# A change to a kernel

A Trainium2 kernel in raw Bass. Each change is traced through the code before it is run; then its result is given, and at the end why.

## The inputs

From the reference program:

~~~python
D_MODEL = 2048
BATCH = 1
SEQ = 256
DEPTH = 1
CHUNK = 64
HEAD_DIM = 128
N_MIX_HEADS = D_MODEL // HEAD_DIM
SB_HEADS = N_MIX_HEADS // 2
RET_HEADS = N_MIX_HEADS - SB_HEADS
SB_WIDTH = SB_HEADS * HEAD_DIM
RET_WIDTH = RET_HEADS * HEAD_DIM
MIX_WIDTH = SB_WIDTH + RET_WIDTH
IN_WIDTH = 3 * SB_WIDTH + 4 * RET_WIDTH
Q_BLOCK = 128
ROPE_THETA = 10000.0
PEER_HEADS = 8
PEER_KEYS = 128
PEER_EXPERTS = PEER_KEYS * PEER_KEYS
PEER_KEY_DIM = 256
PEER_HALF = PEER_KEY_DIM // 2
PEER_TOPK = 16
PEER_TOKEN_BLOCK = 128
LN_EPS = 1e-5
NORM_EPS = 1e-6
DEEPNORM_ALPHA = (2.0 * DEPTH) ** 0.25
DEEPNORM_BETA = (8.0 * DEPTH) ** -0.25
kernel_name = 'hybrid_sb_retention_peer_block'
_drawn_inputs = setup_inputs
def setup_inputs(seed: int = 0) -> dict:
    key = jax.random.key(seed)
    ks = jax.random.split(key, 14)
    f32 = jnp.float32
    def nrm(k, shape, scale):
        return scale * jax.random.normal(k, shape, f32)
    return {
        'x': jax.random.normal(ks[0], (BATCH, SEQ, D_MODEL), f32),
        'w_in': nrm(ks[1], (DEPTH, D_MODEL, IN_WIDTH), D_MODEL ** -0.5),
        'sb_norm_w': 1.0 + nrm(ks[2], (DEPTH, SB_WIDTH), 0.02),
        'ret_norm_w': 1.0 + nrm(ks[3], (DEPTH, RET_WIDTH), 0.02),
        'w_out': nrm(ks[4], (DEPTH, MIX_WIDTH, D_MODEL), DEEPNORM_BETA * MIX_WIDTH ** -0.5),
        'ln1_w': 1.0 + nrm(ks[5], (DEPTH, D_MODEL), 0.02),
        'ln1_b': nrm(ks[6], (DEPTH, D_MODEL), 0.02),
        'w_pq': nrm(ks[7], (DEPTH, D_MODEL, PEER_HEADS * PEER_KEY_DIM), D_MODEL ** -0.5),
        'sub_keys': nrm(ks[8], (DEPTH, PEER_HEADS, 2, PEER_KEYS, PEER_HALF), PEER_HALF ** -0.5),
        'expert_u': nrm(ks[9], (DEPTH, PEER_EXPERTS, D_MODEL), D_MODEL ** -0.5),
        'expert_v': nrm(ks[10], (DEPTH, PEER_EXPERTS, D_MODEL), DEEPNORM_BETA),
        'ln2_w': 1.0 + nrm(ks[11], (DEPTH, D_MODEL), 0.02),
        'ln2_b': nrm(ks[12], (DEPTH, D_MODEL), 0.02),
    }
def setup_inputs(seed=0):
    import zlib
    import numpy as np
    out = dict(_drawn_inputs(seed))
    spreads = {}
    factors = {'ret_norm_w': 3.145, 'ln2_w': 8.46, 'ln2_b': 8.457, 'sb_norm_w': 2.842}
    for name, (base, spread) in spreads.items():
        noise = np.random.default_rng([zlib.crc32(name.encode()), seed]).standard_normal(out[name].shape)
        drawn = base * np.exp(spread * noise) if base else spread * noise
        out[name] = __import__('jax').numpy.asarray(drawn.astype(out[name].dtype))
    for name, factor in factors.items():
        out[name] = (out[name] * factor).astype(out[name].dtype)
    return out
~~~

## The kernel

This version passes the check below. Parts that the changes do not touch are left out, as marked.

~~~python
from contextlib import ExitStack
import numpy as np
import concourse.bass as bass
from concourse import mybir
P = 128
SEQ, D = 256, 2048
TB = SEQ // P
KT = D // P
HD = 128
SBH, RTH = 8, 8
INW = 3 * SBH * HD + 4 * RTH * HD
CHUNK = 64
PH, PKEYS, TOPK = 8, 128, 16
SETS = 2 * PH
EXPERTS = PKEYS * PKEYS
NT = EXPERTS // P
COLS = 512
# ... lines 18 to 22 left out
G_IN, G_OUT, G_PQ = INW // COLS, D // COLS, D // COLS
# ... lines 24 to 26 left out
Q_V = Q_U + NT * 4
RAWS, SPLITS = 4, 4
PAIRS = NT // 2
PAIRS_A = 26
SOFT = TB * PH
PICKS = PAIRS_A
GATE0 = PICKS + 2
# ... lines 34 to 36 left out
AT_TURN, AT_Z, AT_SUMS, AT_VALUES = 2, 4, 9, 13
GATES = SEQ // 4
LATE = 2 * PAIRS_A - 1
AT_MIX0, AT_MIX1 = 24, 11
HALF = KT // 2
ROWS = 4
DMA1, DMA4 = 16, 16 * ROWS
# ... lines 44 to 50 stand in the diff
        base = 16512
        def at(name, shape, dt, offset):
            return nc.alloc_sbuf_tensor_at(name, [P, *shape], dt, offset=offset)
        A_HI, A_LO = base, base + 16384
# ... lines 55 to 60 stand in the diff
        split_hi = at("split_hi", [SPLITS, COLS], f32r, SPL)
        split_lo = at("split_lo", [SPLITS, COLS], f32r, SPL + 8192)
        small = at("small", [2, P], f32, KEEP)
        picks_t = at("picks_t", [3, SEQ], f32, KEEP + 1024)
# ... lines 65 to 73 stand in the diff
        proj = at("proj", [TB, INW], f32, W0)
        x_nat = at("x_nat", [TB, D], f32, W0 + 57344)
        mixed = at("mixed", [TB, D], f32, W0 + 73728)
        x1_cols = at("x1_cols", [TB, D], f32, W0 + 73728)
        cst = at("cst", [4608], f32, W0 + 90112)
        norm_w = at("norm_w", [D], f32, W0 + 108544)
        qk_t = at("qk_t", [2, 2, SEQ], f32, W0 + 116736)
# ... lines 81 to 90 left out
        q_t = at("q_t", [KT, SEQ], f32, W0 + 32768)
# ... lines 92 to 98 left out
        pos_u = at("pos_u", [TB * PH, TOPK], u32, T0 + 5120)
        pos_f = at("pos_f", [2, TB * PH, TOPK], f32, T0 + 6144)
        pos_i = at("pos_i", [2, TB * PH, TOPK], u32, T0 + 8192)
# ... lines 102 to 107 left out
        head_i = at("head_i", [2, 2, TOPK], u32, W0 + 92160)
        head_b = at("head_b", [2, TOPK], f32, W0 + 92416)
        head_p = at("head_p", [2, TOPK], u32, W0 + 92544)
# ... lines 111 to 114 left out
        ps = ctx.enter_context(nc.psum_tensor("ps", [P, 8, COLS], f32))
        x1_dram = nc.dram_tensor("x1_dram", (P, TB, D), f32, kind="Internal").ap()
        ident, iota = small[:, 0, :], small[:, 1, :]
# ... lines 118 to 135 left out
        score_free = sem("score_free")
# ... lines 137 to 154 left out
        picks_turned, picks_ready = sem("picks_turned"), sem("picks_ready")
        dist_ready, hot_ready, weighted, gate_ready, gates_free = (
            sem(n) for n in ("dist_ready", "hot_ready", "weighted", "gate_ready", "gates_free"))
        ranked, set_staged, set_kept = sem("ranked"), sem("set_staged"), sem("set_kept")
        ones_ready, late_used = sem("ones_ready"), sem("late_used")
# ... lines 160 to 169 left out
        MEAN, VAR, RSTD, NHALF, SHIFT, BN = 0, 16, 48, 80, 112, 160
        class Chain:
            def __init__(self, eng, s):
                self.eng, self.sem, self.n = eng, s, 0
            def step(self, instruction):
                self.n += 1
                instruction.then_inc(self.sem, 1)
                self.eng.wait_ge(self.sem, self.n)
            def add(self, instruction):
                self.n += 1
                instruction.then_inc(self.sem, 1)
# ... lines 181 to 198 left out
        def _(sp):
            def dense(view, first_q, g, wait, col=None):
# ... lines 201 to 223 left out
            def u_half(i, k):
                j = i * 2 + k // 2
                for r in range(ROWS):
                    sp.dma_start(raw[32 * r:32 * r + 32, k, :, :].rearrange("p a (b d) -> p (a b) d", b=2),
                                 u_rows[k % 2, r, :, bass.ds(j * 4, 4), :]).then_inc(raw_ready[k], 16)
            def u_pair(i):
                for k in range(RAWS):
                    sp.wait_ge(dve_turned, turned_at(k, i - 1))
                    u_half(i, k)
            def v_half(j, hf, slot):
                sp.dma_start(raw[:, slot, :, :].rearrange("p a b -> p (a b)"),
                             v_v[bass.ds(j * P, P), hf * 1024:hf * 1024 + 1024]).then_inc(raw_ready[slot], 16)
# ... lines 236 to 295 left out
        def _(pe):
            pe.sem_inc(split_free, SPLITS)
            def turn(fill, sources):
                if fill >= 4:
                    pe.wait_ge(turn_done, fill - 3)
                for i, s in enumerate(sources):
                    last = nc.tensor.transpose(ps[:, 4 + fill % 4, i * P:(i + 1) * P], s, ident)
                last.then_inc(turned, 1)
# ... lines 304 to 307 left out
            def dense(g, parity, after=None):
                pe.wait_ge(acc_free, g + 1)
                for k in range(KT):
                    pe.wait_ge(lo_ready, g * KT + (k + 1))
                    for b in range(TB):
                        c = slice(b * P, (b + 1) * P)
                        last = three(ps[:, 2 * parity + b, :], act_hi[:, k, c], act_lo[:, k, c],
                                     split_hi[:, k % SPLITS, :], split_lo[:, k % SPLITS, :], k == 0, k == KT - 1)
                    last.then_inc(split_free, 1)
# ... lines 317 to 328 left out
            def sb_head(it):
                def after(k):
                    if k == AT_TURN:
                        pe.wait_ge(staged, it + 1)
                        pe.wait_ge(qk_out, it)
                        for n in range(4):
                            last = nc.tensor.transpose(ps[:, 4, n * P:(n + 1) * P], stage[:, n // 2, n % 2, :], ident)
                        last.then_inc(qk_turned, 1)
# ... lines 337 to 363 left out
            def rt_cols(it, kind):
                first = (3 * SBH + kind * RTH + it) * HD
                return slice(first, first + HD)
            def turn_qk(it):
                pe.wait_ge(qk_out, SBH)
                pe.wait_ge(q_out, it)
                for n in range(4):
                    last = nc.tensor.transpose(ps[:, 4, n * P:(n + 1) * P], proj[:, n % 2, rt_cols(it, n // 2)], ident)
                last.then_inc(qk_turned, 1)
            def z_product(it):
# ... lines 374 to 378 left out
                nc.tensor.matmul(ps[:, 5, 256:384], qk_t[:, p, 1, P:SEQ], qk_t[:, p, 0, P:SEQ],
# ... lines 380 to 389 left out
            def turn_mixed(kind, f):
                b, col = f // 2, (kind * HALF + f % 2 * 4) * P
                pe.wait_ge(sb_ready, (b + 1) * SBH) if kind == 0 else pe.wait_ge(mixed_ready, b + 1)
                turn(F_MIX + 4 * kind + f, [mixed[:, b, col + i * P:col + (i + 1) * P] for i in range(4)])
            def rt_heads(first):
                def after(k):
                    n, it = first + k, (first + k) // 2
# ... lines 397 to 408 left out
            def out_half(pair, kind, after=None):
                for s in range(2):
                    if kind == 0:
                        pe.wait_ge(acc_free, G_IN + 2 * pair + s + 1)
                    for kk in range(HALF):
                        k, n = kind * HALF + kk, s * HALF + kk
                        pe.wait_ge(lo_ready, Q_OUT + (2 * pair + kind) * 2 * HALF + n + 1)
                        for b in range(TB):
                            c = slice(b * P, (b + 1) * P)
                            last = three(ps[:, 2 * s + b, :], act_hi[:, k, c], act_lo[:, k, c],
                                         split_hi[:, n % SPLITS, :], split_lo[:, n % SPLITS, :], k == 0, k == KT - 1)
                        last.then_inc(split_free, 1)
# ... lines 421 to 432 left out
            for f in range(4):
                for i in range(4):
                    last = nc.tensor.transpose(ps[:, 4 + f, i * P:(i + 1) * P], keys_nat[:, 4 * f + i, :], ident)
                last.then_inc(keys_turned, 1)
# ... lines 437 to 450 left out
            first = G_IN + G_OUT
            dense(first, 0, second_half)
            dense(first + 1, 1)
            with pe.Fori(1, G_PQ // 2) as i:
                for s in range(2):
                    dense(i * 2 + (first + s), s)
# ... lines 457 to 460 left out
            for f in range(8):
                if f >= 2:
                    pe.wait_ge(sc_out, f - 1)
                for i in range(4):
                    s, b = f % 4 * 4 + i, f // 4
                    last = nc.tensor.matmul(ps[:, 2 + f % 2, i * P:(i + 1) * P], q_t[:, s, b * P:(b + 1) * P],
                                            keys_t[:, s, :], start=True, stop=True)
                last.then_inc(sc_ready, 1)
            def score_pair(pair, after=None):
                for q in range(8):
                    if q % 4 == 0:
                        pe.wait_ge(score_free, pair * 2 + (q // 4 + 1))
                    pe.wait_ge(lo_ready, pair * 8 + (Q_U + q + 1))
                    for i in range(4):
                        last = three(ps[:, q // 4, 0:SEQ], split_hi[:, q % SPLITS, i * P:(i + 1) * P],
                                     split_lo[:, q % SPLITS, i * P:(i + 1) * P], act_hi[:, q % 4 * 4 + i, :],
                                     act_lo[:, q % 4 * 4 + i, :], q % 4 == 0 and i == 0, q % 4 == 3 and i == 3)
                    last.then_inc(split_free, 1)
                    if after:
                        after(q)
# ... lines 481 to 506 stand in the diff
                score_pair(i)
            score_pair(PAIRS - 1)
            def value_tile(n0, t, first, last_tile):
                pe.wait_ge(w_lo, (n0 // 4 + t + 1) if isinstance(n0, int) else n0 // 4 + (t + 1))
# ... lines 511 to 516 stand in the diff
                        last = three(ps[:, b * 4 + q % 4, :], whalf_hi[:, t, c], whalf_lo[:, t, c],
                                     split_hi[:, q % SPLITS, :], split_lo[:, q % SPLITS, :], first, last_tile)
                    last.then_inc(split_free, 1)
            def value_pair(n0, first):
                for t in range(2):
                    value_tile(n0, t, first and t == 0, False)
            pe.wait_ge(gates_free, GATES + 2)
            value_pair(0, True)
            with pe.Fori(1, NT // 2 - 1) as i:
                value_pair(i * 8, False)
            value_tile(NT * 4 - 8, 0, False, False)
            pe.wait_ge(w_lo, NT)
            pe.wait_ge(lo_ready, Q_V + NT * 4)
            for b in range(TB):
                c = slice(b * P, (b + 1) * P)
                for q in range(4):
                    last = three(ps[:, b * 4 + q, :], whalf_hi[:, 1, c], whalf_lo[:, 1, c], split_hi[:, q, :],
                                 split_lo[:, q, :], False, True)
                last.then_inc(values_ready, 1)
        @block.scalar
        def _(act):
            chain = Chain(act, a_chain)
# ... lines 539 to 549 left out
            def dense_group(g, parity, evacuate, after=None, by_rows=False):
# ... lines 551 to 555 left out
                if evacuate:
                    evacuate(g, parity)
# ... lines 558 to 563 left out
            def turned_hi(first, begin=0, end=8):
                for f in range(first + begin, first + end):
                    act.wait_ge(turned, f + 1)
                    fb, k = fill_place(f - first)
# ... lines 568 to 573 left out
            def to_proj(stride, first):
                def evacuate(g, parity):
                    act.wait_ge(split_free, g * KT + (KT + SPLITS))
                    nc.scalar.activation(proj[:, :, bass.ds(g * (stride * COLS) + first * COLS, COLS)],
                                         ps[:, 2 * parity:2 * parity + 2, :], ACT.Copy).then_inc(acc_free, 1)
# ... lines 579 to 582 left out
            def sb_head(it):
                def after(q):
# ... lines 585 to 593 left out
                    if q == AT_Z + 5:
                        act.wait_ge(soft_abs, it + 1)
                        nc.scalar.activation(soft_l[:, :], soft_l[:, :], ACT.Exp, scale=-1.0).then_inc(soft_exp, 1)
                    if q == AT_Z + 6:
                        act.wait_ge(soft_exp, it + 1)
                        nc.scalar.activation(soft_l[:, :], soft_l[:, :], ACT.Ln, bias=1.0).then_inc(soft_ready, 1)
# ... lines 600 to 603 left out
                    if q == AT_VALUES + 4:
                        act.wait_ge(o_ready, it + 1)
                        nc.scalar.activation(mixed[:, :, bass.ds(it * HD, HD)],
# ... lines 607 to 626 left out
            def rt_heads(first):
                def after(q):
                    n, it = first + q - 4, (first + q - 4) // 2
# ... lines 630 to 655 left out
            def scale_last(n, buf):
                act.wait_ge(shift_ready, n + 1)
                part = x_piece(buf, 3)
                nc.scalar.activation(part, part, ACT.Identity, scale=stats[:, RSTD + TB - 1:RSTD + TB],
                                     bias=stats[:, SHIFT:SHIFT + 1]).then_inc(last_scaled, 1)
# ... lines 661 to 665 left out
            def to_q(g, parity):
                n = g - G_IN - G_OUT
                act.wait_ge(split_free, g * KT + KT + SPLITS)
                nc.scalar.activation(q_nat[:, :, n * COLS:(n + 1) * COLS], ps[:, 2 * parity:2 * parity + 2, :],
# ... lines 670 to 675 left out
            to_q(g, g % 2)
            def split_u(pair, q, part_a):
                act.wait_ge(dve_turned, turned_at(q // 2, pair))
                act.wait_ge(split_free, pair * 8 + (Q_U + q + 1))
                src = u_cols[:, q // 2, q % 2, :] if part_a else ps[:, 4 + q % 4, :]
                nc.scalar.activation(split_hi[:, q % SPLITS, :], src, ACT.Copy).then_inc(hi_ready, 1)
# ... lines 682 to 689 stand in the diff
            def hot_rows(n, parity):
                act.wait_ge(dist_ready, n + 1)
# ... lines 692 to 698 stand in the diff
                    act.wait_ge(ranked, n - 1)
                nc.scalar.activation(head_s[:, s, :, :], sc3[:, bass.ds(n * 2, 2), :], ACT.Copy
                                     ).then_inc(set_staged, 1)
            def keep_set(n, s):
                act.wait_ge(ranked, n + 1)
                nc.scalar.activation(idx_f[:, bass.ds(n, 1), :, :].rearrange("p a c k -> p (a c) k"), head_i[:, s, :, :],
                                     ACT.Copy)
                nc.scalar.activation(best[:, bass.ds(n, 1), :].rearrange("p a k -> p (a k)"), head_b[:, s, :], ACT.Copy)
                nc.scalar.activation(pos_u[:, bass.ds(n, 1), :].rearrange("p a k -> p (a k)"), head_p[:, s, :],
                                     ACT.Copy).then_inc(set_kept, 1)
            def u_pair(pair, part_a, next_a, late_tiles=(), groups=None, kept=None, staged_set=None):
                for q in range(4, 8):
                    split_u(pair, q, part_a)
                gelu(pair, 0, 0 in late_tiles)
                if kept is not None:
                    keep_set(*kept)
                if staged_set is not None:
                    stage_set(*staged_set)
                split_u(pair + 1, 0, next_a)
                if groups is not None:
                    hot_rows(groups, 0)
                for q in range(1, 4):
                    split_u(pair + 1, q, next_a)
                gelu(pair, 1, 1 in late_tiles)
                if groups is not None:
                    hot_rows(groups + 1, 1)
            act.wait_ge(x1_out, 16)
            act.sem_inc(late_used, 2)
# ... lines 727 to 738 left out
            u_pair(0, True, True)
            with act.Fori(0, PH - 1) as i:
                u_pair(i * 2 + 1, True, True, kept=(i * 2, 0), staged_set=(i * 2 + 2, 0))
                u_pair(i * 2 + 2, True, True, kept=(i * 2 + 1, 1), staged_set=(i * 2 + 3, 1))
            u_pair(SOFT - 1, True, True, kept=(SOFT - 2, 0))
            u_pair(SOFT, True, True, kept=(SOFT - 1, 1))
            with act.Fori(SOFT + 1, PAIRS_A - 6) as i:
                u_pair(i, True, True)
# ... lines 747 to 749 left out
            with act.Fori(PAIRS_A - 6, PAIRS_A - 1) as i:
                u_pair(i, True, True)
            u_pair(PAIRS_A - 1, True, False, (1,))
            u_pair(PICKS, False, False, (0, 1))
            with act.Fori(GATE0 - 1, GATE0 - 1 + GATES // 2) as i:
                u_pair(i, False, False, (0, 1), i * 2 - (2 * GATE0 - 2))
            with act.Fori(GATE0 - 1 + GATES // 2, PAIRS - 1) as i:
                u_pair(i, False, False, (0, 1))
            for q in range(4, 8):
                split_u(PAIRS - 1, q, False)
            def split_w(n, t, static=False):
                act.wait_ge(split_free, n + (Q_V + SPLITS + 4 * t - 4) if static or t > 0 else n + (Q_V + SPLITS - 4))
                nc.scalar.activation(whalf_hi[:, t % 2, :],
                                     wexp[:, bass.ds(n // 4 + t, 1), :].rearrange("p a t -> p (a t)"), ACT.Copy
                                     ).then_inc(w_hi, 1)
            act.wait_ge(gates_free, GATES + 2)
# ... lines 766 to 771 left out
            act.wait_ge(late_used, NT - LATE + 2)
            with act.Fori(0, NT // 2 - 1) as i:
# ... lines 774 to 779 left out
            n = NT * 4 - 8
# ... lines 781 to 785 left out
        def _(dve):
            chain = Chain(dve, v_chain)
            vec = nc.vector
            def split(n, q):
                dve.wait_ge(hi_ready, n + (q + 1))
                vec.tensor_tensor(split_lo[:, q % SPLITS, :], raw[:, q // 2, q % 2, :],
                                  split_hi[:, q % SPLITS, :].bitcast(f32), ALU.subtract).then_inc(lo_ready, 1)
# ... lines 793 to 797 left out
            def turned_lo(first, order, begin=0, end=8):
                for f in range(first + begin, first + end):
                    dve.wait_ge(turn_hi, order * 8 + f - first + 1)
                    fb, k = fill_place(f - first)
                    vec.tensor_tensor(act_lo[:, k:k + 4, fb * P:(fb + 1) * P],
                                      ps[:, 4 + f % 4, :].rearrange("p (k t) -> p k t", k=4),
                                      act_hi[:, k:k + 4, fb * P:(fb + 1) * P].bitcast(f32), ALU.subtract
# ... lines 805 to 810 left out
            def sb_head(it):
                def after(q):
                    if q == AT_Z + 4:
                        dve.wait_ge(soft_abs, it + 1)
                        vec.tensor_tensor(z_sb[:, :], ps[:, 5, 0:384], masked, ALU.subtract).then_inc(z_masked, 1)
                    if q == AT_Z + 7:
# ... lines 817 to 819 left out
                        vec.scalar_tensor_tensor(out=soft_p[:, :], in0=z_sb[:, :], scalar=0.0, in1=soft_l[:, :],
                                                 op0=ALU.max, op1=ALU.add).then_inc(soft_max, 1)
                        dve.wait_ge(soft_max, it + 1)
                        vec.tensor_tensor(soft_p[:, :], soft_p[:, :], causal, ALU.mult).then_inc(spm_ready, 1)
                    if q == AT_SUMS + 4:
                        dve.wait_ge(c_ready, it + 1)
                        vec.tensor_tensor(soft_p[:, :], z_sb[:, :], ps[:, 6, 0:384], ALU.subtract).then_inc(la_ready, 1)
# ... lines 827 to 840 left out
            def decayed(it):
# ... lines 842 to 844 left out
                vec.tensor_tensor(soft_a[:, p, :], ps[:, 5, 0:384], decay[:, it, :], ALU.mult).then_inc(a_ready, 1)
            def sb_variances():
# ... lines 847 to 850 left out
                dve.wait_ge(v_chain, chain.n)
# ... lines 852 to 856 left out
            def sb_norm(b, h):
                dve.wait_ge(rstd_ready, 1)
                r, cols = RSTD + SBH * b + h, slice(h * HD, h * HD + HD)
                vec.scalar_tensor_tensor(out=mixed[:, b, cols], in0=mixed[:, b, cols], scalar=stats[:, r:r + 1],
                                         in1=norm_w[:, cols], op0=ALU.mult, op1=ALU.mult).then_inc(sb_ready, 1)
# ... lines 862 to 869 left out
            def head_variances():
                dve.wait_ge(v_chain, chain.n)
                for it in range(RTH):
                    head_moments(it)
                dve.wait_ge(v_chain, chain.n)
                vec.tensor_scalar(stats[:, VAR:VAR + TB * RTH].rearrange("p (b h) -> p b h", b=TB),
                                  moments[:, :, :, 1], NORM_EPS, None, ALU.add).then_inc(var_ready, 1)
            NORM_STEPS = TB * 5
            def norm_step(step):
                b, part = (step // 4, step % 4) if step < TB * 4 else (step - TB * 4, 4)
# ... lines 880 to 887 left out
                else:
                    dve.wait_ge(v_chain, chain.n)
# ... lines 890 to 893 left out
            def mixed_lo(kind, f):
                dve.wait_ge(turn_hi, HALF + 4 * kind + f + 1)
                k = kind * HALF + f % 2 * 4
                part = act_hi[:, k:k + 4, f // 2 * P:(f // 2 + 1) * P]
                vec.tensor_tensor(act_lo[:, k:k + 4, f // 2 * P:(f // 2 + 1) * P],
                                  ps[:, 4 + f, :].rearrange("p (k t) -> p k t", k=4), part.bitcast(f32),
                                  ALU.subtract).then_inc(turn_done, 1)
# ... lines 901 to 930 left out
            def residual(g):
                dve.wait_ge(split_free, Q_OUT + g // 2 * 4 * HALF + (3 + g % 2) * HALF + SPLITS)
                s, part = g % 2, x_nat[:, :, g * COLS:(g + 1) * COLS]
                vec.scalar_tensor_tensor(out=part, in0=part, scalar=ALPHA, in1=ps[:, 2 * s:2 * s + 2, :],
                                         op0=ALU.mult, op1=ALU.add).then_inc(acc_free, 1)
# ... lines 936 to 945 left out
            def row_stats(n):
                for b in range(TB):
                    chain.add(vec.bn_aggr(stats[:, MEAN + 2 * b:MEAN + 2 * b + 2], stats[:, BN + 24 * b:BN + 24 * b + 24]))
                dve.wait_ge(v_chain, chain.n)
# ... lines 950 to 952 left out
                last = MEAN + 2 * (TB - 1)
# ... lines 954 to 956 left out
            def norm_piece(buf, w, b_, n, turned_cols=False):
                blk, cols, part = n % 2, slice(n // 2 * 1024, n // 2 * 1024 + 1024), x_piece(buf, n)
# ... lines 959 to 961 left out
                if turned_cols:
                    for r in range(ROWS):
                        some = slice(256 * r, 256 * r + 256)
                        last = vec.scalar_tensor_tensor(out=strided(x_piece(x1_cols, n))[:, r, :, :],
# ... lines 966 to 968 left out
                                                        op0=ALU.mult, op1=ALU.add)
                    return last
                return vec.scalar_tensor_tensor(out=part, in0=part, scalar=stats[:, RSTD + blk:RSTD + blk + 1],
                                                in1=b_[:, cols], op0=ALU.mult, op1=ALU.add)
# ... lines 973 to 992 left out
            def split_u(pair, q):
                dve.wait_ge(hi_ready, pair * 8 + (Q_U + q + 1))
                vec.tensor_tensor(split_lo[:, q % SPLITS, :], ps[:, 4 + q % 4, :],
                                  split_hi[:, q % SPLITS, :].bitcast(f32), ALU.subtract).then_inc(lo_ready, 1)
            def turn_u(pair, k, part_a=False):
                dve.wait_ge(raw_ready[k], pair * DMA4 + (U_RAW + DMA4))
                if part_a:
                    if not (isinstance(pair, int) and pair == 0):
                        dve.wait_ge(lo_ready, pair * 8 + (Q_U + 2 * k - 6))
                    dst = u_cols[:, k, :, :]
                else:
                    if not (isinstance(pair, int) and pair == PAIRS_A and k < 2):
                        dve.wait_ge(lo_ready, pair * 8 + (Q_U + 2 * k - 2))
                    dst = ps[:, 4 + k % 2 * 2:6 + k % 2 * 2, :]
                vec.transpose(dst.rearrange("p a (c g i) -> p g (a c) i", g=4, i=32),
# ... lines 1008 to 1014 left out
            class LoopChain:
                def __init__(self, i, first, steps):
                    self.i, self.first, self.steps, self.n = i, first, steps, 0
                def add(self, instruction):
                    self.n += 1
                    instruction.then_inc(v_chain, 1)
                    return self.n
                def until(self, n):
                    dve.wait_ge(v_chain, self.i * self.steps + (self.first + n))
# ... lines 1024 to 1030 left out
            c0 = chain.n
            def rank_set(lc, n, s):
# ... lines 1033 to 1040 left out
                top = [lc.add(vec.max(top_v[:, c, 0:8], cols[c])) for c in range(2)]
                left = []
                for c in range(2):
                    lc.until(top[c])
                    lc.add(vec.max_index(head_i[:, s, c, 0:8], top_v[:, c, 0:8], cols[c]))
                    left.append(lc.add(vec.match_replace(half_rest[c], top_v[:, c, 0:8], cols[c], LOWEST)))
                low = []
                for c in range(2):
                    lc.until(left[c])
                    low.append(lc.add(vec.max(top_v[:, c, 8:16], half_rest[c])))
                turn_u(n + 1, 1, True)
                lc.until(low[1])
                sums = lc.add(vec.tensor_tensor(cand[:, :, :], top_v[:, 0, :].unsqueeze(2).to_broadcast([P, TOPK, TOPK]),
                                                top_v[:, 1, :].unsqueeze(1).to_broadcast([P, TOPK, TOPK]), ALU.add))
                for c in range(2):
                    lc.add(vec.max_index(head_i[:, s, c, 8:16], top_v[:, c, 8:16], half_rest[c]))
                lc.until(sums)
                first = lc.add(vec.max(head_b[:, s, 0:8], pairs))
                turn_u(n + 1, 2, True)
                lc.until(first)
                lc.add(vec.max_index(head_p[:, s, 0:8], head_b[:, s, 0:8], pairs))
                rest_of = lc.add(vec.match_replace(rest[:, :], head_b[:, s, 0:8], pairs, LOWEST))
                lc.until(rest_of)
                second = lc.add(vec.max(head_b[:, s, 8:16], rest[:, :]))
# ... lines 1065 to 1067 left out
            with dve.Fori(0, PH) as i:
                lc = LoopChain(i, c0, TOP_STEPS)
                for s in range(2):
                    rank_set(lc, i * 2 + s, s)
                assert lc.n == TOP_STEPS, lc.n
            chain.n += PH * TOP_STEPS
# ... lines 1074 to 1085 stand in the diff
                    split_turn(pair, k)
                    if k == 2:
                        if groups is not None:
                            dve.wait_ge(gates_free, groups + 2)
                        late_tile(pair, -1)
                if groups is not None:
                    apply_gates(groups, 0)
                for k in (4, 5):
                    split_turn(pair, k)
                    if k == 4:
                        if groups is not None:
                            dve.wait_ge(gates_free, groups + 3)
                        late_tile(pair, 0)
                if groups is not None:
                    apply_gates(groups + 1, 1)
                if between:
                    between()
            def softmax_start():
                dve.wait_ge(set_kept, SOFT + 2)
                chain.step(vec.tensor_copy(gsum[:, 0, :], best[:, :, 0]))
                vec.tensor_tensor(best[:, :, :], best[:, :, :], gsum[:, 0, :].unsqueeze(2)
                                  .to_broadcast([P, TB * PH, TOPK]), ALU.subtract).then_inc(best_ready, 1)
                chain.step(vec.tensor_scalar(pos_i[:, 0, :, :], pos_u[:, :, :], 4, None, ALU.logical_shift_right))
                chain.step(vec.tensor_scalar(pos_i[:, 1, :, :], pos_u[:, :, :], TOPK - 1, None, ALU.bitwise_and))
                chain.step(vec.tensor_copy(flat(pos_f[:, :, :, :], "p a b c -> p (a b c)"),
# ... lines 1111 to 1115 left out
            c1 = chain.n
            with dve.Fori(0, TB * PH // 2) as i:
                lc = LoopChain(i, c1, DEC_STEPS)
                pair = i + (SOFT + 2)
                def compare(h):
                    row = pos_f[:, h, bass.ds(i * 2, 2), :].rearrange("p a k -> p (a k)")
                    return lc.add(vec.tensor_tensor(onehot[h][:, :, :], row.unsqueeze(2).to_broadcast([P, 2 * TOPK, TOPK]),
                                                    iota[:, 0:TOPK].unsqueeze(1).to_broadcast([P, 2 * TOPK, TOPK]),
                                                    ALU.is_equal))
                def select(h):
                    o4 = onehot[h][:, :, :].rearrange("p (a k) j -> p a k j", a=2)
                    return lc.add(vec.tensor_tensor(o4, o4, idx_f[:, bass.ds(i * 2, 2), h, :].unsqueeze(2)
                                                    .to_broadcast([P, 2, TOPK, TOPK]), ALU.mult))
                def collect(h):
                    dst = pick_n[:, h, :, :].rearrange("p b k -> p (b k)")
                    return lc.add(vec.tensor_reduce(dst[:, bass.ds(i * 2 * TOPK, 2 * TOPK)], onehot[h][:, :, :], AX.X,
                                                    ALU.add))
# ... lines 1133 to 1143 left out
            chain.n += TB * PH // 2 * DEC_STEPS
            def softmax_end():
                dve.wait_ge(exp_ready, 1)
                chain.step(vec.tensor_reduce(gsum[:, 0, :], best[:, :, :], AX.X, ALU.add))
                chain.step(vec.reciprocal(gsum[:, 1, :], gsum[:, 0, :]))
                vec.tensor_tensor(pick_n[:, 2, :, :].rearrange("p b (h k) -> p (b h) k", k=TOPK), best[:, :, :],
                                  gsum[:, 1, :].unsqueeze(2).to_broadcast([P, TB * PH, TOPK]), ALU.mult
# ... lines 1151 to 1153 left out
                turn_u(PAIRS_A, k)
            softmax_end()
            dve.wait_ge(lo_ready, Q_U + 8 * PAIRS_A)
            for k in range(2):
                split_u(PAIRS_A, 2 * k)
                split_u(PAIRS_A, 2 * k + 1)
# ... lines 1160 to 1173 stand in the diff
            with dve.Fori(GATE0 + GATES // 2, PAIRS - 1) as i:
                u_pair(i)
            split_turn(PAIRS - 1, 2, False)
            late_tile(PAIRS - 1, -1)
            split_turn(PAIRS - 1, 3, False)
            def split_w(n, t):
                dve.wait_ge(w_hi, (n // 4 + t + 1) if isinstance(n, int) else n // 4 + (t + 1))
                vec.tensor_tensor(whalf_lo[:, t % 2, :], wexp[:, bass.ds(n // 4 + t, 1), :].rearrange("p a t -> p (a t)"),
                                  whalf_hi[:, t % 2, :].bitcast(f32), ALU.subtract).then_inc(w_lo, 1)
# ... lines 1183 to 1188 left out
            with dve.Fori(0, NT // 2 - 1) as i:
# ... lines 1190 to 1195 left out
            n = NT * 4 - 8
# ... lines 1197 to 1201 left out
            for b in range(TB):
                dve.wait_ge(values_ready, b + 1)
                chain.step(vec.scalar_tensor_tensor(out=y_out[:, b, :], in0=x1_back[:, b, :], scalar=ALPHA,
                                                    in1=ps[:, 4 * b:4 * b + 4, :].rearrange("p n c -> p (n c)"),
                                                    op0=ALU.mult, op1=ALU.add))
                for c in range(4):
                    at_c = BN + 24 * b + 6 * c
                    chain.add(vec.bn_stats(stats[:, at_c:at_c + 6], y_out[:, b, c * COLS:(c + 1) * COLS]))
            dve.wait_ge(v_chain, chain.n)
# ... lines 1211 to 1214 left out
        def _(pool):
            chain = Chain(pool, g_chain)
            eng = nc.gpsimd
            eng.memset(stats[:, NHALF:NHALF + 32], -0.5).then_inc(halfexp, 1)
            eng.memset(scales[:, 0:1], SCALE).then_inc(scales_ready, 1)
            eng.memset(scales[:, 1:2], 1.0).then_inc(scales_ready, 1)
            def stage_head(it):
                pool.wait_ge(qk_turned, it)
                qk = proj[:, :, 0:2 * SBH * HD].rearrange("p b (a c) -> p a b c", a=2)
                eng.tensor_tensor(stage[:, :, :, :], qk[:, :, :, bass.ds(it * HD, HD)],
                                  scales[:, :].unsqueeze(2).unsqueeze(3).to_broadcast([P, 2, TB, HD]), ALU.mult
# ... lines 1226 to 1229 left out
            def rotary(kind, b, g):
# ... lines 1231 to 1234 left out
                chain.add(eng.tensor_tensor(rot[:, 1, :, 0:half], xs[:, :, half:HD],
                                            sin_t[:, b:b + 1, 0:half].to_broadcast([P, RTH, half]), ALU.mult))
                in_tile(g, 6)
                chain.add(eng.tensor_tensor(rot[:, 1, :, half:HD], xs[:, :, 0:half],
                                            sin_t[:, b:b + 1, half:HD].to_broadcast([P, RTH, half]), ALU.mult))
                in_tile(g, 9)
                chain.step(eng.tensor_tensor(rot[:, 0, :, :], xs,
                                             cos_t[:, b:b + 1, :].to_broadcast([P, RTH, HD]), ALU.mult))
                in_tile(g, 13)
                eng.tensor_tensor(xs, rot[:, 0, :, :], rot[:, 1, :, :], ALU.add).then_inc(rot_ready, 1)
# ... lines 1245 to 1260 left out
            def norm_last(n, buf, w, b_, done):
                pool.wait_ge(last_scaled, n + 1)
                part, cols = x_piece(buf, 3), slice(1024, D)
                chain.step(eng.tensor_tensor(part, part, w[:, cols], ALU.mult))
                if n == 0:
                    runs = "p (r c q) -> p r c q"
                    eng.tensor_tensor(strided(x_piece(x1_cols, 3)), part.rearrange(runs, r=ROWS, c=8),
                                      b_[:, cols].rearrange(runs, r=ROWS, c=8), ALU.add).then_inc(done, 1)
                else:
                    eng.tensor_tensor(part, part, b_[:, cols], ALU.add).then_inc(done, 1)
            pool.wait_ge(halfexp, 1)
            for n in range(4):
                pool.wait_ge(var_ready, n + 1)
                w = 16 if n < 2 else TB
                eng.tensor_tensor(stats[:, RSTD:RSTD + w], stats[:, VAR:VAR + w],
                                  stats[:, NHALF:NHALF + w], ALU.pow).then_inc(rstd_ready, 1)
                if n == 1:
                    pool.wait_ge(norms_in, 32)
                    for b in range(TB):
                        pool.wait_ge(gated, b + 1)
                        cols = slice(INW - RTH * HD, INW)
                        eng.tensor_tensor(proj[:, b, cols], proj[:, b, cols], norm_w[:, SBH * HD:D], ALU.mult
                                          ).then_inc(gate_weighted, 1)
                if n == 2:
                    norm_last(0, x_nat, ln_w, ln_b, x1_last)
                    def split_lo_u(pair, q):
                        pool.wait_ge(hi_ready, pair * 8 + (Q_U + q + 1))
                        eng.tensor_tensor(split_lo[:, q % SPLITS, :], u_cols[:, q // 2, q % 2, :],
                                          split_hi[:, q % SPLITS, :].bitcast(f32), ALU.subtract).then_inc(lo_ready, 1)
# ... lines 1290 to 1294 left out
                    eng.memset(wexp[:, LATE:free_rows, :], 1.0).then_inc(ones_ready, 1)
# ... lines 1296 to 1299 left out
                    eng.memset(wexp[:, free_rows:kept_rows, :], 1.0)
                    pool.wait_ge(topk_done, 1)
                    eng.memset(wexp[:, kept_rows:NT, :], 1.0).then_inc(ones_ready, 1)
                    pool.wait_ge(picks_ready, 1)
                    def distances(n, parity, wait):
                        if wait:
                            pool.wait_ge(gate_ready, n - 1)
                        eng.tensor_tensor(hot[:, parity, :, :, :],
                                          iota.unsqueeze(1).unsqueeze(1).to_broadcast([P, 2, 4, P]),
                                          picks_t[:, 0:2, bass.ds(n * 4, 4)].unsqueeze(3).to_broadcast([P, 2, 4, P]),
# ... lines 1310 to 1320 stand in the diff
                            distances(i * 2 + (s + 2), s, True)
                    weigh(GATES - 2, 0)
                    weigh(GATES - 1, 1)
            norm_last(1, y_out, ln2w, ln2b, y_last)
def constant_tables():
    inv = 10000.0 ** (-np.arange(0, HD, 2, dtype=np.float32) / HD)
    ang = np.arange(SEQ, dtype=np.float32)[:, None] * inv.astype(np.float32)[None, :]
    ang = np.concatenate([ang, ang], -1).astype(np.float32)
# ... lines 1329 to 1332 left out
    j, i = np.arange(P)[:, None], np.arange(SEQ)[None, :]
# ... lines 1334 to 1339 left out
    cst = np.concatenate([by_block(cos), by_block(sin), decay, (r >= c), np.ones((P, P)), causal,
                          np.where(causal, 0.0, BIG)], -1).astype(np.float32)
    small = np.stack([np.eye(P), np.broadcast_to(np.arange(P), (P, P))], 1).astype(np.float32)
    return np.ascontiguousarray(cst), np.ascontiguousarray(small)
_INS = ["x", "w_in", "sb_norm_w", "ret_norm_w", "w_out", "ln1_w", "ln1_b", "w_pq", "sub_keys",
        "expert_u", "expert_v", "ln2_w", "ln2_b"]
# ... lines 1346 to 1352 stand in the diff
    for name, a in named:
        arrays[f"in_{name}"] = a
        args.append(nc.dram_tensor(f"in_{name}", a.shape, mybir.dt.from_np(a.dtype), kind="ExternalInput").ap())
    args.append(nc.dram_tensor("out_y", (1, SEQ, D), mybir.dt.float32, kind="ExternalOutput").ap())
    layer_kernel(nc, *args)
    r = _run(nc, [arrays], core_ids=[0])
    return r.results[0]["out_y"]
~~~

## The check

Each version is built for the chip and then run in the instruction-level simulator with its race detector on. The run must end, and the outputs must be finite and agree with the reference within bounds. A version can fail by a data race, a semaphore race, a deadlock, NaN or inf, wrong values, a read of memory that it has not written, or a refusal by the build. The simulator fills memory that was never written with NaN and refuses most reads of bytes that still belong to an earlier tile.

## Change 1, to the kernel above

~~~diff
--- before.py
+++ after.py
@@ -44,7 +44,7 @@
 F_X, F_MIX, F_X1, F_Q = 0, 8, 16, 24
 def layer_kernel(nc, x, w_in, sb_norm_w, ret_norm_w, w_out, ln1_w, ln1_b, w_pq, sub_keys,
                  expert_u, expert_v, ln2_w, ln2_b, tables, small_tables, out):
-    f32, f32r, u32 = mybir.dt.float32, mybir.dt.float32r, mybir.dt.uint32
+    f32, f32r, u32, bf16 = mybir.dt.float32, mybir.dt.float32r, mybir.dt.uint32, mybir.dt.bfloat16
     ACT, ALU, AX = mybir.ActivationFunctionType, mybir.AluOpType, mybir.AxisListType
     ctx = ExitStack()
     with ctx:
@@ -55,6 +55,7 @@
         RAW, SPL = base + 32768, base + 49152
         KEEP = base + 65536
         W0 = 98272
+        SPARE = 1152
         act_hi = at("act_hi", [KT, SEQ], f32r, A_HI)
         act_lo = at("act_lo", [KT, SEQ], f32r, A_LO)
         raw = at("raw", [RAWS, 2, COLS], f32, RAW)
@@ -65,9 +66,11 @@
         stats = at("stats", [256], f32, KEEP + 4096)
         moments = at("moments", [TB, RTH, 2], f32, W0 + 127616)
         soft_a = at("soft_a", [2, 384], f32, KEEP + 5120)
-        pick_n = at("pick_n", [3, TB, P], f32, KEEP + 5120)
+        pick_n = at("pick_n", [3, TB, P], f32, SPARE + 11776)
         hot = at("hot", [2, 2, 4, P], f32, KEEP + 5120)
-        late = at("late", [2, SEQ], f32, KEEP + 13312)
+        hot_b = at("hot_b", [2, 2, 4, P], bf16, SPARE)
+        rows_b = at("rows_b", [2, 4, 3, P], bf16, SPARE + 4096)
+        weights = at("weights", [SEQ, 3], bf16, SPARE + 10240)
         whalf_hi = at("whalf_hi", [2, SEQ], f32r, KEEP + 5120)
         whalf_lo = at("whalf_lo", [2, SEQ], f32r, KEEP + 7168)
         wexp = at("wexp", [NT, SEQ], f32, W0)
@@ -481,26 +484,33 @@
             def picks_after(q):
                 if q == 5:
                     pe.wait_ge(topk_done, 1)
-                    for a, bank, col in ((0, 2, 0), (1, 3, 0), (2, 2, SEQ)):
+                    for a in range(2):
                         for b in range(TB):
-                            last = nc.tensor.transpose(ps[:, bank, col + b * P:col + (b + 1) * P],
-                                                       pick_n[:, a, b, :], ident)
+                            last = nc.tensor.transpose(ps[:, 2, a * SEQ + b * P:a * SEQ + (b + 1) * P], pick_n[:, a, b, :],
+                                                       ident)
+                    last.then_inc(picks_turned, 1)
+            def weights_after(q):
+                if q == 3:
+                    pe.wait_ge(picks_ready, 1)
+                    for b in range(TB):
+                        last = nc.tensor.transpose(ps[:, 2, b * P:(b + 1) * P], pick_n[:, 2, b, :], ident)
                     last.then_inc(picks_turned, 1)
             def gates_after(n0):
                 def after(q):
                     if q % 4 == 1:
                         n, parity = n0 + q // 4, q // 4
                         pe.wait_ge(weighted, n + 1)
-                        pe.wait_ge(gates_free, n + 1)
+                        pe.wait_ge(gates_free, n + 2)
                         for i in range(4):
-                            last = nc.tensor.matmul(ps[:, 2 + parity, i * P:(i + 1) * P], hot[:, parity, 1, i, :],
-                                                    hot[:, parity, 0, i, :], start=True, stop=True)
+                            for part in range(3):
+                                last = nc.tensor.matmul(ps[:, 2, i * P:(i + 1) * P], hot_b[:, parity, 1, i, :],
+                                                        rows_b[:, parity, i, part, :], start=part == 0, stop=part == 2)
                         last.then_inc(gate_ready, 1)
                 return after
             with pe.Fori(0, PICKS) as i:
                 score_pair(i)
             score_pair(PICKS, picks_after)
-            score_pair(PICKS + 1)
+            score_pair(PICKS + 1, weights_after)
             with pe.Fori(GATE0, GATE0 + GATES // 2) as i:
                 score_pair(i, gates_after(i * 2 - 2 * GATE0))
             with pe.Fori(GATE0 + GATES // 2, PAIRS - 1) as i:
@@ -511,6 +521,8 @@
                 for q in range(4 * t, 4 * t + 4):
                     if first and q < 2:
                         pe.wait_ge(score_free, NT + q + 1)
+                    if first and q == 3:
+                        pe.wait_ge(late_used, NT - LATE + 2)
                     pe.wait_ge(lo_ready, n0 + (Q_V + q + 1))
                     for b in range(TB):
                         c = slice(b * P, (b + 1) * P)
@@ -682,8 +694,8 @@
             def gelu(pair, t, is_late):
                 act.wait_ge(split_free, pair * 8 + (Q_U + SPLITS + 4 * t + 4))
                 if is_late:
-                    act.wait_ge(late_used, pair * 2 + (t + 1 - LATE))
-                    dst = late[:, t, :]
+                    act.wait_ge(late_used, pair * 2 + (t + 2 - LATE))
+                    dst = ps[:, 3, t * SEQ:(t + 1) * SEQ]
                 else:
                     dst = wexp[:, bass.ds(pair * 2 + t, 1), :].rearrange("p a t -> p (a t)")
                 nc.scalar.activation(dst, ps[:, t, 0:SEQ], ACT.Gelu).then_inc(score_free, 1)
@@ -692,7 +704,8 @@
                 d = hot[:, parity, :, :, :].rearrange("p a t k -> p (a t k)")
                 nc.scalar.activation(d, d, ACT.Abs).then_inc(abs_ready, 1)
                 act.wait_ge(abs_ready, n + 1)
-                nc.scalar.activation(d, d, ACT.Relu, scale=-1.0, bias=1.0).then_inc(hot_ready, 1)
+                nc.scalar.activation(hot_b[:, parity, :, :, :].rearrange("p a t k -> p (a t k)"), d, ACT.Relu, scale=-1.0,
+                                     bias=1.0).then_inc(hot_ready, 1)
             sc3 = scores[:, :, :, :].rearrange("p b s k -> p (b s) k")
             def stage_set(n, s):
                 if not isinstance(n, int):
@@ -1074,12 +1087,12 @@
             def late_tile(pair, t):
                 dve.wait_ge(score_free, pair * 2 + (t + 3))
                 row = wexp[:, bass.ds(pair * 2 + t, 1), :].rearrange("p a t -> p (a t)")
-                vec.tensor_tensor(row, row, late[:, t % 2, :], ALU.mult).then_inc(late_used, 1)
+                vec.tensor_tensor(row, row, ps[:, 3, t % 2 * SEQ:(t % 2 + 1) * SEQ], ALU.mult).then_inc(late_used, 1)
             def apply_gates(n, parity):
                 dve.wait_ge(gate_ready, n + 1)
                 part = wexp[:, :, bass.ds(n * 4, 4)]
                 dve.wait_ge(late_used, n + (2 * GATE0 - LATE + 2))
-                vec.tensor_tensor(part, part, ps[:, 2 + parity, :].rearrange("p (t j) -> p j t", t=4), ALU.mult
+                vec.tensor_tensor(part, part, ps[:, 2, :].rearrange("p (t j) -> p j t", t=4), ALU.mult
                                   ).then_inc(gates_free, 1)
             def u_pair(pair, groups=None, between=None):
                 for k in (2, 3):
@@ -1160,14 +1173,21 @@
                 turn_u(PAIRS_A, k + 2)
             def picks_out():
                 dve.wait_ge(picks_turned, 1)
-                chain.step(vec.tensor_copy(picks_t[:, 0, :], ps[:, 2, 0:SEQ]))
-                chain.step(vec.tensor_copy(picks_t[:, 1, :], ps[:, 3, 0:SEQ]))
-                vec.tensor_copy(picks_t[:, 2, :], ps[:, 2, SEQ:2 * SEQ]).then_inc(picks_ready, 1)
+                chain.add(vec.tensor_copy(picks_t[:, 0, :], ps[:, 2, 0:SEQ]))
+                vec.tensor_copy(picks_t[:, 1, :], ps[:, 2, SEQ:2 * SEQ]).then_inc(picks_ready, 1)
+            def weights_out():
+                dve.wait_ge(picks_turned, 2)
+                left = picks_t[:, 2, :]
+                chain.step(vec.tensor_copy(weights[:, :, 0], ps[:, 2, 0:SEQ]))
+                chain.step(vec.tensor_tensor(left, ps[:, 2, 0:SEQ], weights[:, :, 0], ALU.subtract))
+                chain.step(vec.tensor_copy(weights[:, :, 1], left))
+                chain.step(vec.tensor_tensor(left, left, weights[:, :, 1], ALU.subtract))
+                vec.tensor_copy(weights[:, :, 2], left).then_inc(picks_ready, 1)
                 dve.sem_inc(gates_free, 2)
             dve.wait_ge(ones_ready, 1)
             u_pair(PICKS, between=picks_out)
             dve.wait_ge(ones_ready, 2)
-            u_pair(PICKS + 1)
+            u_pair(PICKS + 1, between=weights_out)
             with dve.Fori(GATE0, GATE0 + GATES // 2) as i:
                 u_pair(i, i * 2 - 2 * GATE0)
             dve.wait_ge(gates_free, GATES + 2)
@@ -1310,11 +1330,13 @@
                                           ALU.subtract).then_inc(dist_ready, 1)
                     def weigh(n, parity):
                         pool.wait_ge(hot_ready, n + 1)
-                        rows = hot[:, parity, 1, :, :]
-                        eng.tensor_tensor(rows, rows, picks_t[:, 2, bass.ds(n * 4, 4)].unsqueeze(2)
-                                          .to_broadcast([P, 4, P]), ALU.mult).then_inc(weighted, 1)
+                        eng.tensor_tensor(rows_b[:, parity, :, :, :],
+                                          hot_b[:, parity, 0, :, :].unsqueeze(2).to_broadcast([P, 4, 3, P]),
+                                          weights[:, bass.ds(n * 4, 4), :].unsqueeze(3).to_broadcast([P, 4, 3, P]), ALU.mult
+                                          ).then_inc(weighted, 1)
                     distances(0, 0, False)
                     distances(1, 1, False)
+                    pool.wait_ge(picks_ready, 2)
                     with pool.Fori(0, GATES // 2 - 1) as i:
                         for s in range(2):
                             weigh(i * 2 + s, s)
@@ -1346,7 +1368,7 @@
 def kernel(**inputs):
     import concourse.bacc as _bacc
     from concourse.bass_utils import run_bass_kernel_spmd as _run
-    nc = _bacc.Bacc("TRN2", target_bir_lowering=False, num_devices=1)
+    nc = _bacc.Bacc("TRN2", target_bir_lowering=False, num_devices=1, dynamic_dma_scratch_size=1024)
     cst, small = constant_tables()
     arrays, args = {}, []
     named = [(n, np.ascontiguousarray(inputs[n])) for n in _INS] + [("tables", cst), ("small_tables", small)]
~~~

### Trace

1. Hunks in order.
- `bf16` and `SPARE = 1152` are added.
- `pick_n` moves to SPARE+11776, and `late` is removed. `hot_b`, `rows_b` and `weights` are new in the spare area.
- PE: picks go to bank 2 only, and `weights_after` is new. Gates use bank 2 only, with three bf16 matmuls per token and `gates_free` n+2. `value_tile` waits on `late_used` at q 3.
- ACT: the late `gelu` writes PSUM bank 3 with its wait raised by one. `hot_rows` writes `hot_b`.
- DVE: `late_tile` reads bank 3 and `apply_gates` reads bank 2. `picks_out` is split, and `weights_out` is new.
- Pool: `weigh` writes `rows_b` and waits for `picks_ready` 2.
- Builder: `dynamic_dma_scratch_size=1024`.

2. Does the new space fit?
- `hot_b`: 2·2·4·128·2 = 4096 bytes, 1152 to 5248.
- `rows_b`: 2·4·3·128·2 = 6144 bytes, to 11392.
- `weights`: 256·3·2 = 1536 bytes, to 12928.
- `pick_n`: 3·2·128·4 = 3072 bytes, to 16000.
The old `base` is 16512 = 16384 + 128, and 1152 = 1024 + 128, so the same 128 bytes stay above the smaller scratch. 16000 is below 16512 and the tensors do not overlap. The Trainium skill ties the scratch to descriptors built for the Pool queue. Every printed DMA is on `sp`, so the smaller scratch is not stressed by a printed line.

3. Bank 3 as the late buffer: can ACT write it while DVE reads the other half? The Trainium skill's PSUM page says two engines on one bank and quadrant collide even at disjoint columns, so two slots would be unsafe. LATE = 51.
- Tile 51 (pair 25, t 1) waits `late_used` 50+1+2−51 = 2, met by `act.sem_inc(late_used, 2)`.
- Tile 52 waits 3, which is DVE's increment for tile 51.
- Tile 100 waits 51, so 49 tiles (51 to 99) are consumed.
- Tile 127 waits 78, so tile 126 is consumed.
DVE reads tile T only at `score_free` T+3, which is the gelu of T given two initial credits. Writes and reads in bank 3 therefore alternate strictly, and the raised constant is what closes the question.

4. Who else touches bank 3? Picks no longer go there. The value product writes bank 3 for b 0, q 3, and now waits `late_used` 128−51+2 = 79. Tiles 51 to 127 are 77, plus 2 gives 79, so this is after the last read. Bank 2 is first reused at q 2, after `pe.wait_ge(gates_free, GATES + 2)`. No overlap remains at the hand-over.

5. Does alternation on one late slot deadlock the steady loop? ACT pair i does splits 4 to 7, gelu 2i, splits 0 to 3 of pair i+1, then gelu 2i+1. Gelu 2i needs tile 2i−1, which DVE consumes at k 2. Gelu 2i+1 needs tile 2i, consumed by `late_tile(pair, 0)` at k 4. The body of `split_turn` is left out; its name and indices suggest that k 4 needs only the first splits of pair i+1, which ACT makes before gelu 2i+1. No cycle shows in the printed order.

6. The tail: gelu 127 needs tile 126 consumed. The last two late tiles and last two gelus lie in left-out lines on ACT and DVE. A DVE order that split V before tile 126, against an ACT order with both gelus first, would hang; those lines are unseen. PE's new wait at q 3 follows its wait on `score_free` 130, so gelu 127 is already finished then. This stays as residual risk.

7. Gate bank 2. Credits come from `dve.sem_inc(gates_free, 2)`. Gate 0 waits 2, gate 1 waits 3 (gate 0 applied), gate 63 waits 65 (gate 62 applied). DVE reads after `gate_ready` n+1. PE writes and DVE reads are serial in bank 2. Could PE stall at q 5 of pair 28 while DVE needs PE? Applying gate 0 follows the splits q 4 to 7, whose slots need PE done through q 3; `split_free` for q 5 is also already counted. Its late wait is 0+56−51+2 = 7, tiles 51 to 55, and tile 55 is consumed at k 2. Gate 2 at pair 29 q 1 waits for gate 1's application, after DVE's first four splits of pair 29; ACT needs only pair 28 q 4 to 7 from PE plus `hot_rows(2, 0)`, whose distances need gate 0. It progresses.

8. Picks into bank 2: columns 0–255 and 256–511 fill the bank. `picks_out` uses `chain.add` for the first copy, so only the second carries `picks_ready`. Can PE overwrite columns 0–255, or Pool read `picks_t[:, 0]`, too early? The Trainium skill's PSUM page calls the VectorE queue strict FIFO, with increments on completion, and its VectorE page adds a drain after each operation. The hazard of a stale read by the next VectorE operation does not arise, since neither copy reads the other's output. Printed `norm_piece` likewise marks only its last of four writes. The second increment covers the first copy.

9. `weights_after` at pair 27 q 3 waits `picks_ready` 1. That comes at the end of DVE's pair 26, which needs no later PE step. `pick_n[:, 2]` was ready at `topk_done`, and its new address is shared with no printed tensor. In `weights_out` each dependent operation is separated by `chain.step`, and bank 2 is last read in a stepped subtract. `sem_inc` may precede the final copy's completion, but PE also waits on `weighted`, and Pool waits on `picks_ready` 2.

10. Buffer reuse by parity. `hot_rows(n)` overwrites `hot_b` of n−2. It waits `dist_ready` n+1, and that distance waited `gate_ready` n−1, so both PE and the earlier `weigh` have finished. `rows_b` is rewritten by `weigh(n)`, later on Pool than `distances(n)`. Readers of the fresh data wait on `hot_ready` and `weighted`. Nothing is unordered.

11. Values: the left side is the plain one-hot of array 1, the right side one-hot 0 times weight, so the product equals the old one with the weight moved across. Three bf16 parts hold about 24 bits of the weight, each product with 0 or 1 is exact, and accumulation is fp32. `start` at part 0 clears bank bits, but the previous token's group is already complete and its data stays.

12. Legality: each VectorE instruction has one PSUM tensor input, PSUM writes are fp32 from ACT or PE, and Pool touches only SBUF. `weigh` uses three free dimensions, within the three-dimensional form. Both matmul operands are bf16.

13. Weighing up: the riskiest access is ACT writing bank 3 beside DVE reads, closed by `late_used` at `t + 2 - LATE`, with the PE wait closing the tail. The unseen tail order leaves a small chance of a hang. The forecast is a pass.

Verdict before the run: it passes the check (chance of passing: 80 in 100).

### Result

The version passed the check. It also gave the right result on a Trainium2 chip.

## Why change 1 passed

A near version failed with a data race:

~~~text
PsumBankConflict: PSUM bank conflict (core 0): DVE READ(ps) and the earlier PE WRITE(ps) both use PSUM bank 1, partitions 0-31, and nothing orders them: the earlier instruction is PE instruction #5008 and engine DVE is only synchronized with PE instructions through #4976.
Prior Instruction I-3472 :  PE Matmult out=[dt.float32@ps_set+512:[[4096, 128], [1, 256]]] in=[dt.float32r@act_lo_50_set+512:[[4096, 128], [1, 256]], dt.float32r@split_hi_52_set+256:[[2048, 128], [1, 128]]] start_tensor_calc=False stop_tensor_calc=False tile_size=(128, 128) tile_position=(0, 0) 
[cut]
~~~

From that version to this one (the hunks that bear on the fault; 4 others are left out):

~~~diff
--- before.py
+++ after.py
@@ -485,8 +485,14 @@
                 if q == 5:
                     pe.wait_ge(topk_done, 1)
-                    for a, bank, col in ((0, 2, 0), (1, 3, 0), (2, 2, SEQ)):
+                    for a in range(2):
                         for b in range(TB):
-                            last = nc.tensor.transpose(ps[:, bank, col + b * P:col + (b + 1) * P],
-                                                       pick_n[:, a, b, :], ident)
+                            last = nc.tensor.transpose(ps[:, 2, a * SEQ + b * P:a * SEQ + (b + 1) * P], pick_n[:, a, b, :],
+                                                       ident)
+                    last.then_inc(picks_turned, 1)
+            def weights_after(q):
+                if q == 3:
+                    pe.wait_ge(picks_ready, 1)
+                    for b in range(TB):
+                        last = nc.tensor.transpose(ps[:, 2, b * P:(b + 1) * P], pick_n[:, 2, b, :], ident)
                     last.then_inc(picks_turned, 1)
             def gates_after(n0):
@@ -495,8 +501,8 @@
                         n, parity = n0 + q // 4, q // 4
                         pe.wait_ge(weighted, n + 1)
-                        pe.wait_ge(gates_free, n + 1)
+                        pe.wait_ge(gates_free, n + 2)
                         for i in range(4):
                             for part in range(3):
-                                last = nc.tensor.matmul(ps[:, 2 + parity, i * P:(i + 1) * P], hot_b[:, parity, 1, i, :],
+                                last = nc.tensor.matmul(ps[:, 2, i * P:(i + 1) * P], hot_b[:, parity, 1, i, :],
                                                         rows_b[:, parity, i, part, :], start=part == 0, stop=part == 2)
                         last.then_inc(gate_ready, 1)
@@ -516,4 +522,6 @@
                     if first and q < 2:
                         pe.wait_ge(score_free, NT + q + 1)
+                    if first and q == 3:
+                        pe.wait_ge(late_used, NT - LATE + 2)
                     pe.wait_ge(lo_ready, n0 + (Q_V + q + 1))
                     for b in range(TB):
@@ -687,6 +695,6 @@
                 act.wait_ge(split_free, pair * 8 + (Q_U + SPLITS + 4 * t + 4))
                 if is_late:
-                    act.wait_ge(late_used, pair * 2 + (t + 1 - LATE))
-                    dst = ps[:, t, SEQ:2 * SEQ]
+                    act.wait_ge(late_used, pair * 2 + (t + 2 - LATE))
+                    dst = ps[:, 3, t * SEQ:(t + 1) * SEQ]
                 else:
                     dst = wexp[:, bass.ds(pair * 2 + t, 1), :].rearrange("p a t -> p (a t)")
@@ -1080,10 +1088,10 @@
                 dve.wait_ge(score_free, pair * 2 + (t + 3))
                 row = wexp[:, bass.ds(pair * 2 + t, 1), :].rearrange("p a t -> p (a t)")
-                vec.tensor_tensor(row, row, ps[:, t % 2, SEQ:2 * SEQ], ALU.mult).then_inc(late_used, 1)
+                vec.tensor_tensor(row, row, ps[:, 3, t % 2 * SEQ:(t % 2 + 1) * SEQ], ALU.mult).then_inc(late_used, 1)
             def apply_gates(n, parity):
                 dve.wait_ge(gate_ready, n + 1)
                 part = wexp[:, :, bass.ds(n * 4, 4)]
                 dve.wait_ge(late_used, n + (2 * GATE0 - LATE + 2))
-                vec.tensor_tensor(part, part, ps[:, 2 + parity, :].rearrange("p (t j) -> p j t", t=4), ALU.mult
+                vec.tensor_tensor(part, part, ps[:, 2, :].rearrange("p (t j) -> p j t", t=4), ALU.mult
                                   ).then_inc(gates_free, 1)
             def u_pair(pair, groups=None, between=None):
@@ -1166,9 +1174,11 @@
             def picks_out():
                 dve.wait_ge(picks_turned, 1)
-                chain.step(vec.tensor_copy(picks_t[:, 0, :], ps[:, 2, 0:SEQ]))
-                chain.step(vec.tensor_copy(picks_t[:, 1, :], ps[:, 3, 0:SEQ]))
+                chain.add(vec.tensor_copy(picks_t[:, 0, :], ps[:, 2, 0:SEQ]))
+                vec.tensor_copy(picks_t[:, 1, :], ps[:, 2, SEQ:2 * SEQ]).then_inc(picks_ready, 1)
+            def weights_out():
+                dve.wait_ge(picks_turned, 2)
                 left = picks_t[:, 2, :]
-                chain.step(vec.tensor_copy(weights[:, :, 0], ps[:, 2, SEQ:2 * SEQ]))
-                chain.step(vec.tensor_tensor(left, ps[:, 2, SEQ:2 * SEQ], weights[:, :, 0], ALU.subtract))
+                chain.step(vec.tensor_copy(weights[:, :, 0], ps[:, 2, 0:SEQ]))
+                chain.step(vec.tensor_tensor(left, ps[:, 2, 0:SEQ], weights[:, :, 0], ALU.subtract))
                 chain.step(vec.tensor_copy(weights[:, :, 1], left))
                 chain.step(vec.tensor_tensor(left, left, weights[:, :, 1], ALU.subtract))
~~~

The place most likely to break is the late tile kept in PSUM. In the near version `gelu` wrote `dst = ps[:, t, SEQ:2 * SEQ]`, the upper half of the bank whose lower half holds the scores. The same `gelu` then raised `score_free`, which lets PE refill columns 0–255 of that bank, while `late_tile` read columns 256–511. Its message fits: the PE write is `ps_set+512` with 256 columns, in bank 1, and DVE is synchronized with PE only through #4976, before #5008. The DVE read is likely `late_tile(pair, -1)`, since -1 % 2 is 1.

The deciding rule is the PSUM page's: two engines may not use one bank and quadrant together, even at disjoint columns. The message agrees.

This version puts the tile in bank 3, which `score_pair` never writes. It keeps one tile live: `pair * 2 + (t + 2 - LATE)` makes tile 52 wait for 3, that is two credits plus the use of tile 51. Gates and picks use bank 2 only, and gate n waits `gates_free` n+2. At the hand-over `value_tile` waits `late_used` 128 − 51 + 2 = 79, the two credits plus all 77 late tiles, before PE writes bank 3.

The trace in hindsight. Step 3 decided it, with step 4 closing the hand-over; both counts hold: tile 127 waits 78, and the 77 tiles plus two credits make 79. One false phrase, step 12: "PSUM writes are fp32 from ACT or PE"; in part B `turn_u` also writes `ps` with `vec.transpose`, fp32 and unchanged.

Step 8 cites the drain without the VectorE page's warning that it is "not a data-visibility fence"; that the second copy's increment covers the first is an inference, which the simulator and chip passes support. Steps 5 and 6 rested on the left-out body of `split_turn` and the left-out tails. The pass settles the doubt about a hang in this run.

To carry over. When a buffer moves from SBUF into PSUM, check every other engine's access to that whole bank, not only to its columns, and recount the waits so that writer and reader alternate there, including at the hand-over to the bank's next user.
